# A change to a kernel

A Trainium2 kernel in Tile. Each change is traced through the code before it is run; then its result is given, and at the end why.

## The inputs

From the reference program:

~~~python
D_MODEL = 1024
BATCH = 1
SEQ = 1024
DEPTH = 2
CHUNK = 64
Q_BLOCK = 128
N_MIXERS = 2
N_HEADS = 16
HEAD_DIM = 64
D_ATT = N_HEADS * HEAD_DIM
SSM_GROUP = 16
D_SSM = D_MODEL
N_GROUPS = D_SSM // SSM_GROUP
STATE = 64
_FF_RAW = -(-8 * D_MODEL // 3)
D_FF = -(-_FF_RAW // 256) * 256
N_FOX = (DEPTH + 1) // 2
N_S5 = DEPTH // 2
EPS = 1e-6
DT_MIN = 1e-3
DT_MAX = 1e-1
kernel_name = 'hybrid_fox_s5_sandwich_trunk'
~~~

The reference program's inputs, by name, type and shape:

~~~text
x: float32 [1, 1024, 1024]
fox_w_in: float32 [1, 1024, 4112]
fox_b_f: float32 [1, 16]
fox_q_gain: float32 [1, 64]
fox_k_gain: float32 [1, 64]
fox_w_out: float32 [1, 1024, 1024]
s5_w_in: float32 [1, 1024, 1024]
s5_log_dt: float32 [1, 64]
s5_lam_re: float32 [1, 64, 64]
s5_lam_im: float32 [1, 64, 64]
s5_b_re: float32 [1, 64, 64, 16]
s5_b_im: float32 [1, 64, 64, 16]
s5_c_re: float32 [1, 64, 16, 64]
s5_c_im: float32 [1, 64, 16, 64]
s5_d: float32 [1, 1024]
s5_w_glu: float32 [1, 1024, 1024]
s5_w_out: float32 [1, 1024, 1024]
mix_pre_gain: float32 [2, 1024]
mix_post_gain: float32 [2, 1024]
ffn_pre_gain: float32 [2, 1024]
ffn_post_gain: float32 [2, 1024]
ffn_w_gate: float32 [2, 1024, 2816]
ffn_w_up: float32 [2, 1024, 2816]
ffn_w_down: float32 [2, 2816, 1024]
~~~

## The kernel

This version passes the check below. Parts that the changes do not touch are left out, as marked.

~~~python
import math
from contextlib import ExitStack, nullcontext
import concourse.bass as bass
import concourse.tile as tile
from concourse import mybir
from concourse.masks import make_identity
from concourse._compat import with_exitstack
F32 = mybir.dt.float32
F32R = mybir.dt.float32r
AF = mybir.ActivationFunctionType
ALU = mybir.AluOpType
P = 128
D = 1024
NT = 8
NH = 16
HD = 64
FF = 2816
NF = FF // P
EPS = 1e-6
NEG = -1e30
NPG = 38
LNEXP = 'natural_log_exp_and_others'
MAGIC = 1.5 * 2.0 ** 23
PROJ = (0, 1)
AHEAD = 30
GP = 0
AX = 1.0
LAG = 8
PTB = (2,)
PVB = (3,)
def f32(ap):
    return ap.bitcast(F32)
class Rings:
    def __init__(self, tc, pool, n):
        self.pool, self.n, self.uid, self.r = pool, n, 0, {}
    def set(self, **rings):
        for k, v in rings.items():
            self.r[k] = [list(v), 0]
    def widen(self, ring, pg):
        l, k = self.r[ring][0], self.r[ring][1] % len(self.r[ring][0])
        self.set(**{ring: l[k:k + 1] + [pg] + l[k + 1:] + l[:k]})
    def __call__(self, ring, shape=(P, D), dt=F32):
        r = self.r[ring]
        pg = r[0][r[1] % len(r[0])]
        r[1] += 1
        self.uid += 1
        return self.pool.tile(list(shape), dt, tag=f"p{pg}", name=f"{ring}_{self.uid}")
class Half:
    def __init__(self, parts, hf):
        self.t, self.c = parts, slice(hf * 512, hf * 512 + 512)
    def __getitem__(self, i):
        return self.t[i[1] // 4][:, i[1] % 4, self.c]
class Operands:
    def __init__(self, T):
        self.T, self.F = T, {}
        self.tiles = {n: T.hp.tile([P, 2, 4, 512], F32R, tag="H", name=T.nm(n)) for n in ("B11", "B21", "B22", "T1")}
    def hold(self, n, i):
        if (n, i) not in self.F:
            self.F[n, i] = self.T.R("hold", (P, 4, 256))
        return self.F[n, i]
    def split(self, n, c, src):
        nc, t = self.T.nc, self.tiles[n]
        nc.scalar.copy(t[:, 0, :, c], src)
        nc.vector.tensor_sub(t[:, 1, :, c], src, f32(t[:, 0, :, c]))
    def put(self, xn, tb, banks):
        T, nc = self.T, self.T.nc
        V = nc.vector
        c, h, ch = slice(tb % 4 * P, tb % 4 * P + P), tb % 4 // 2, slice(tb % 2 * P, tb % 2 * P + P)
        ps = []
        for k0 in (0, 4):
# ... lines 71 to 84 left out
    def late(self, n):
        V, F = self.T.nc.vector, self.F
        pages = [[self.T.R("ops", (P, 2, 512), F32R) for _ in range(2)] for _ in range(2)]
        self.tiles[n] = pages
        for h in range(2):
# ... lines 90 to 94 left out
            for kh in range(2):
                s, c = src[:, 2 * kh:2 * kh + 2], slice(h * 256, h * 256 + 256)
                hi, lo = pages[0][kh][:, :, c], pages[1][kh][:, :, c]
                self.T.nc.scalar.copy(hi, s)
                V.tensor_sub(lo, s, f32(hi))
    def __call__(self, n, k):
        t = self.tiles[n]
        if isinstance(t, list):
            return t[0][k // 2][:, k % 2], t[1][k // 2][:, k % 2]
        return t[:, 0, k], t[:, 1, k]
def weave(*streams):
    st = [[g, 0.0, max(t, 1e-6)] for g, t in streams]
    while st:
        s = min(st, key=lambda e: e[1] / e[2])
        try:
            s[1] += next(s[0])
        except StopIteration:
            st.remove(s)
def run(g):
    for _ in g:
        pass
def chain(*gs):
    for g in gs:
        yield from g
class Trunk:
    def __init__(self, ctx, tc, A, out):
        self.tc, self.nc, self.A, self.out = tc, tc.nc, A, out
        nc = self.nc
        mk = lambda name, bufs, **k: ctx.enter_context(tc.tile_pool(name=name, bufs=bufs, **k))
        self.cst = mk("cst", 1)
        self.hp = mk("hp", 4)
        self.pp = mk("pp", 1)
        self.sm = mk("sm", 4)
        self.sq = mk("sq", 1)
        self.ps = mk("ps", 1, space=bass.MemoryType.PSUM).tile([P, 8 * 512], F32, name="ps")
        self.nS, self.slots = 0, (0, 2)
        self.dr = mk("dr", 1, space=bass.MemoryType.DRAM)
        self.uid = 0
        self.R = Rings(tc, self.pp, NPG)
        self.R.set(raw=[0, 1, 2], wh=[3, 4], wl=[5, 6])
        self.B = {}
        c = self.cst
        self.ident = c.tile([P, P], F32, name="ident")
        make_identity(nc, self.ident)
        nc.scalar.preload_act_table_set("sqrt_and_others")
        self.eps = c.tile([P, 1], F32, name="eps")
        nc.vector.memset(self.eps, EPS)
        self.one = c.tile([P, 1], F32, name="one")
        nc.vector.memset(self.one, 1.0)
        self.lsub, self.proj = nc.vector, PROJ
        self.W, self.loaded, self.cut, self.taken, self.done = [], [], [], 0, {None}
    def nm(self, s):
        self.uid += 1
        return f"{s}{self.uid}"
    def S(self, name, shape=(P, D)):
        self.nS += 1
        return self.bank(self.slots[self.nS % len(self.slots)], 2, shape)
    def bank(self, i, n, shape):
        m = 1
        for x in shape[1:]:
            m *= x
        ps = self.ps[:, i * 512:i * 512 + m]
        if len(shape) == 3:
            ps = ps.rearrange("p (a b) -> p a b", b=shape[2])
        elif len(shape) == 4:
            ps = ps.rearrange("p (a b c) -> p a b c", b=shape[2], c=shape[3])
        return ps
    def pb(self, ring, shape=(P, 512)):
        r = self.B.setdefault(ring, [0])
        bank = ring[r[0] % len(ring)]
        r[0] += 1
        return self.bank(4 + bank, 1, shape)
    def small(self, name, shape=(P, 1)):
        return self.sm.tile(list(shape), F32, tag=name, name=self.nm(name))
    def dram(self, name, shape):
        return self.dr.tile(list(shape), F32, tag=name, name=name)
    def bcast(self, v, n, parts=P):
        return bass.AP(tensor=v.tensor, offset=v.offset, ap=[[0, parts], [1, n]])
    def plan(self, *items):
        self.W += items
    def _load(self, i):
        if i < len(self.W) and i == len(self.loaded) and self.W[i][3] in self.done:
            src, shape = self.W[i][:2]
            raw = self.R(self.W[i][5] if len(self.W[i]) > 5 else "raw", shape)
            self.sp = self.nc.sync.dma_start(raw, src)
            self.loaded.append(raw)
    def _cut(self, i):
        if i < len(self.W) and i == len(self.cut) and self.W[i][4] in self.done:
            self._load(i)
            src, shape, rings = self.W[i][:3]
            raw = self.loaded[i]
            if rings is None:
                self.cut.append(raw)
                return
            if callable(rings):
                self.cut.append(rings(raw))
            else:
                h, l = self.R(rings[0], shape, F32R), self.R(rings[1], shape, F32R)
                self.split(h, l, raw)
                self.cut.append((h, l))
            self._load(i + 1)
            self._load(i + 2)
    def split(self, h, l, src):
        with self.tc.high_priority(-100):
            self.nc.scalar.copy(h, src)
            self.lsub.tensor_sub(l, src, f32(h))
    def take(self, ahead=1):
        i = self.taken
        self.taken += 1
        for j in range(i, i + 1 + ahead):
            self._cut(j)
        return self.cut[i]
    def cols(self, W, col):
        return (W[:, col:col + P].rearrange("(k p) n -> p k n", p=P), (P, 8, P), ("wh", "wl"), None, None)
    def rows(self, W, row, rings):
        return (W[row:row + P, :], (P, D), rings, None, None)
    def mm3(self, ps, lh, ll, rh, rl, start, stop):
        mm = self.nc.tensor.matmul
        mm(ps, lh, rh, start=start, stop=False)
        mm(ps, lh, rl, start=False, stop=False)
        mm(ps, ll, rh, start=False, stop=stop)
    def fm(self, ps, w, hT, half, step=4):
        wh, wl = w
        h, l = hT[half]
        for k in range(8):
            self.mm3(ps, wh[:, k, :], wl[:, k, :], h[:, k, :], l[:, k, :], k == 0, k == 7)
            if k % step == step - 1:
                yield 0.65 * step
    def new_hT(self):
        return [tuple(self.hp.tile([P, 8, 512], F32R, tag="H", name=self.nm("hT")) for _ in range(2))
                for _ in range(2)]
    def rstd(self, src, junk, part=None, out=None):
        nc = self.nc
        V = nc.vector
        ss = self.small("ss")
        s = slice(0 if part is None else 512, D)
        nc.scalar.activation(junk[:, s], src[:, s], AF.Square, accum_out=ss)
        if part is not None:
# ... lines 233 to 235 left out
        v, t, rr = self.small("vv"), self.small("tt"), self.small("rr") if out is None else out
        V.tensor_scalar(v, ss, -0.5 / D, -0.5 * EPS, op0=ALU.mult, op1=ALU.add)
        V.reciprocal(rr, rt)
        V.scalar_tensor_tensor(t, rr, v, rr, op0=ALU.mult, op1=ALU.mult)
        V.scalar_tensor_tensor(rr, t, 1.5, rr, op0=ALU.add, op1=ALU.mult)
        return rr
    def norm(self, src, gain, out, pool=False):
        nc = self.nc
        rr = self.rstd(src, out)
        if pool:
            nc.gpsimd.tensor_mul(out, src, gain)
            self.poolop = nc.gpsimd.tensor_scalar(out, out, rr, 1.0, op0=ALU.mult, op1=ALU.mult)
        else:
            nc.vector.scalar_tensor_tensor(out, src, rr, gain, op0=ALU.mult, op1=ALU.mult)
    def to_fm(self, xn, hl, banks):
        nc = self.nc
        for k0 in (0, 4):
            ps = self.pb(banks, (P, 4, P))
            for k in range(4):
                nc.tensor.transpose(ps[:, k, :], xn[:, (k0 + k) * P:(k0 + k + 1) * P], self.ident)
            h, l = hl(k0)
            nc.scalar.copy(h, ps)
            nc.vector.tensor_sub(l, ps, f32(h))
    def hT_dst(self, hT, tb):
        h, l = hT[tb // 4]
        c = (tb % 4) * P
        return lambda k0: (h[:, k0:k0 + 4, c:c + P], l[:, k0:k0 + 4, c:c + P])
    def gain(self, ring, v):
        g = self.R(ring)
        self.nc.sync.dma_start(g, self.bcast(v, D))
        return g
    def fox_setup(self):
        nc, A, c = self.nc, self.A, self.cst
        self.bones = c.tile([P, P], F32R, name="bones")
# ... lines 270 to 272 left out
        self.cmask = c.tile([P, P], F32, name="cmask")
# ... lines 274 to 277 left out
        for nm_, s in (("fox_q_gain", HD ** -0.5), ("fox_k_gain", 1.0)):
            t = c.tile([P, 1], F32, name=nm_ + "c")
# ... lines 280 to 285 left out
        self.bf = c.tile([NH, 1], F32, name="bf")
# ... lines 287 to 289 left out
        raw = self.R("wr", (P, 8, NH))
# ... lines 291 to 296 left out
        nc, R = self.nc, self.R
# ... lines 298 to 300 left out
        for hf in range(2):
# ... lines 302 to 313 left out
    def forget_sum(self):
        nc = self.nc
        z, t1, ones = self.fgt
        nc.scalar.activation(t1, z, AF.Abs)
        nc.scalar.activation(t1, t1, AF.Exp, scale=-1.0)
        nc.scalar.activation(t1, t1, AF.Ln, bias=self.one[0:NH])
        nc.vector.tensor_scalar_mul(z, z, -1.0)
        nc.vector.scalar_tensor_tensor(t1, z, 0.0, t1, op0=ALU.max, op1=ALU.add)
        nc.vector.tensor_tensor_scan(z, ones, t1, 0.0, op0=ALU.mult, op1=ALU.add)
        nc.sync.dma_start(self.negc, z)
    def qk_proj(self, w, hT, hf, st):
        nc = self.nc
        if "p" not in st:
            st["p"] = [self.R(f"p{i}", dt=F32R) for i in st["pages"]]
        ps = self.pb(self.proj)
        yield from self.fm(ps, w, hT, hf)
        X, Y = st[hf] = self.R("pt", (P, 2, 512)), self.R("pt", (P, 2, 512), F32R)
        with self.tc.high_priority(AHEAD):
            nc.scalar.activation(X[:, 0], ps, AF.Square)
            nc.vector.tensor_copy(X[:, 1], ps)
        nc.scalar.copy(Y[:, 0], X[:, 0])
        nc.vector.tensor_sub(Y[:, 1], X[:, 0], f32(Y[:, 0]))
    def qk_norm(self, which, hf, st):
        nc = self.nc
        X, Y = st[hf]
        p2 = self.pb(self.proj)
# ... lines 340 to 365 left out
        def tr(hf):
            p2 = self.pb(self.proj, (P, 4, 2, HD))
            for i in range(4):
                tb = hf * 4 + i
                nc.tensor.transpose(p2[:, i].rearrange("p a b -> p (a b)"), vf[:, tb * P:tb * P + P], self.ident)
            nc.scalar.copy(vt[hf][:, :, :, 0:HD], p2)
            nc.vector.tensor_sub(vt[hf][:, :, :, HD:P], p2, f32(vt[hf][:, :, :, 0:HD]))
        for hf in range(2):
# ... lines 374 to 425 left out
        for hf in range(2):
# ... lines 427 to 442 left out
        def load_bias(h):
            An[h] = self.R("An")
            nc.sync.dma_start(An[h], self.bcast(self.negc[h:h + 1, :], D))
# ... lines 446 to 524 left out
        self.R.set(pt=list(range(25, 29)))
        att = self.attend(c, o)
        held = [next(att)]
        def until(hp):
            while held and held[0][1] <= hp:
                yield held[0][0]
                held.clear()
                for x in att:
                    held.append(x)
                    break
# ... lines 535 to 544 left out
    def pre_out(self, n):
        self.wo_pre = []
        for _ in range(n):
            self.wo_pre.append(self.take())
            yield 2.0
    def out_proj(self, xload, gpost, gpre, x_d, order=range(8), ops=None):
        nc, R = self.nc, self.R
# ... lines 552 to 557 left out
        def after(tb, ps):
            x, y = R("x"), R("y")
            nc.sync.dma_start(x, xload(tb))
            self.norm(ps, g1, y)
            nc.vector.tensor_add(x, x, y)
            nc.sync.dma_start(x_d[:, tb, :], x)
            y = R("y")
            self.norm(x, g2, y)
            return y
        def turn(t, y):
            if ops:
                ops.put(y, t, (0, 1, 2, 3))
            else:
                self.to_fm(y, self.hT_dst(hT, t), (0, 1, 2, 3))
        pend = []
        for tb in order:
# ... lines 574 to 584 left out
    def ffn_plan(self, i, g_d, extra=()):
        A = self.A
# ... lines 587 to 594 left out
        def rows(r):
            return (Wd[r * P:r * P + P, :], (P, D), None, None, None)
        def sums(first, second):
            def cut(raw):
                b = self.cut[-1]
                t, h, l = self.R("t"), self.R("wdh", sh, F32R), self.R("wdl", sh, F32R)
                if second:
                    V.tensor_sub(t[:, hi], b[:, hi], b[:, lo])
                    V.tensor_sub(t[:, lo], raw[:, hi], t[:, hi])
                    V.tensor_sub(t[:, hi], raw[:, lo], t[:, lo])
                else:
                    V.tensor_sub(t[:, lo], raw, b[:, hi])
                    V.tensor_sub(t[:, hi], b[:, hi], b[:, lo])
                self.split(h, l, t.rearrange("p (a c) -> p a c", a=2))
                return h, l
            return cut
        def ga(x, k0=None):
            src = g_d[x][k0].rearrange("p (a c) -> p a c", a=2) if x < 3 else g_d[3][k0:min(k0 + 2, n)].rearrange("k p c -> p k c")
            m = src.shape[1]
            self.plan((src, (P, m, 512), ("gh", "gl"), None, None, "gr"))
# ... lines 615 to 627 left out
    def gate_up(self, B, g_d, beside=iter(()), when=lambda p, s: False):
        nc, R = self.nc, self.R
        V = nc.vector
        n = NF // 2
        raws, S, E, Z, U = {}, {}, {}, {}, {}
        def load(p, m):
            if p < n:
                raws[p, m] = [self.take(0) for _ in range(2)]
        def split(ring, names, key, src):
            if ring == "a2":
                t = R("a2", (P, 2, 4, P), F32R)
                h, l = t[:, 0], t[:, 1]
            else:
                h, l = R("ah", (P, 8, P), F32R), R("al", (P, 8, P), F32R)
            nc.scalar.copy(h, src)
            V.tensor_sub(l, src, f32(h))
            for i, x in enumerate(names):
                s = slice(4 * i, 4 * i + 4)
                E[key + (x,)] = h[:, s], l[:, s]
        def e1(p, m):
            split("a", ("A11", "A12"), (p, m), raws[p, m][0])
        def sa(p, m):
            r1, r2 = raws[p, m]
            t = S[p, m] = R("S", (P, 8, P))
            V.tensor_add(t[:, 0:4], r2[:, 0:4], r2[:, 4:8])
            V.tensor_sub(t[:, 4:8], t[:, 0:4], r1[:, 0:4])
            split("a", ("S1", "S2"), (p, m), t)
        def sb(p, m):
            t, r2 = raws[p, m]
            V.tensor_sub(t[:, 0:4], t[:, 0:4], r2[:, 0:4])
            V.tensor_sub(t[:, 4:8], t[:, 4:8], S.pop((p, m))[:, 4:8])
            split("a", ("S3", "S4"), (p, m), t)
        def e4(p, m):
            split("a2", ("A22",), (p, m), raws.pop((p, m))[1][:, 4:8])
        def mm(p, m, a, b, bank, start):
            h, l = E.pop((p, m, a))
            for k in range(4):
                bh, bl = B(b, k)
                for i, (x, y) in enumerate(((h, bh), (h, bl), (l, bh))):
                    nc.tensor.matmul(bank, x[:, k], y, start=start and k == i == 0, stop=True, skip_group_check=True)
# ... lines 668 to 679 left out
        for p in range(n):
            bank = {(x, m): self.bank(i + m, 1, (P, 512)) for x, i in (("X", p % 2 * 2), ("Y", 4), ("Z", 6)) for m in (0, 1)}
            z = [[R(r) for _ in range(2)] for r in ("s", "up")]
            def silu(m, x, src=None):
                if not m:
                    nc.scalar.activation(x, x if src is None else src, AF.Silu)
            def times(i, c, by=None):
                s, u = z[0][i][:, c], z[1][i][:, c]
                V.tensor_mul(s, s, u if by is None else by)
            for s in range(14):
# ... lines 690 to 692 left out
                X, Y, Q = (bank[i, m] for i in "XYZ")
# ... lines 694 to 742 left out
    def down(self, finish, begin=lambda tb, m: None, beside=iter(()), steps=((),) * 4, extra=0, last=3):
        nc, R = self.nc, self.R
        V = nc.vector
        n = NF // 2
        lo, hi = slice(0, 512), slice(512, 1024)
        m = {tb: R("m") for tb in (4, 5, 6, 7, 0, 1, 2, 3)}
        X, Y = ([self.bank(2 * tb + i, 1, (P, 512)) for tb in range(4)] for i in (0, 1))
        def mm(bank, g, w, j, tb, start):
            t = slice(tb * P, tb * P + P)
            for i, (x, y) in enumerate(((g[0], w[0]), (g[0], w[1]), (g[1], w[0]))):
                nc.tensor.matmul(bank, x[:, j, t], y[:, j], start=start and i == 0, stop=True, skip_group_check=True)
        for ph in range(3):
            for p in range(n):
                g = self.take()
                if ph:
                    self.take()
                w = self.take()
                for tb in range(4):
                    mm(X[tb], g, w, 0, tb, p == ph == 0)
                    mm(Y[tb], g, w, 1, tb, p == 0)
                if ph == 2 and p < extra:
                    self.take()
                if p in steps[ph]:
                    next(beside, None)
            with self.tc.high_priority(AHEAD):
                for tb in range(4):
                    a, b = m[tb], m[4 + tb]
                    if ph == 0:
                        nc.scalar.copy(a[:, lo], X[tb])
                        V.tensor_add(a[:, lo], a[:, lo], Y[tb])
                    elif ph == 1:
                        nc.scalar.copy(a[:, hi], X[tb])
                        V.tensor_copy(b[:, lo], Y[tb])
                    else:
                        nc.scalar.copy(b[:, hi], Y[tb])
                        V.tensor_add(b[:, lo], b[:, lo], X[tb])
                        V.tensor_add(b[:, hi], b[:, hi], X[tb])
        for tb in range(4, 8):
            finish(tb, m[tb])
        js = list(range((n + 1) // 2))
        for i, grp in enumerate([[j] for j in js[:-last]] + [js[-last:]]):
            ops = [(self.take(), self.take()) for j in grp]
            if i in steps[3]:
                next(beside, None)
            for tb in range(4):
                for j, (g, w) in zip(grp, ops):
                    for k in range(min(2, n - 2 * j)):
                        mm(Y[tb], g, w, k, tb, False)
                if len(grp) > 1:
                    with self.tc.high_priority(AHEAD):
                        V.tensor_add(m[tb][:, hi], m[tb][:, hi], Y[tb])
                    finish(tb, m[tb])
            if i == 0:
                for tb in range(4):
                    begin(tb, m[tb])
        run(beside)
    def exp(self, x, out, tmp):
        V = self.nc.vector
# ... lines 801 to 816 left out
    def s5_small(self):
        nc, A, c, R = self.nc, self.A, self.cst, self.R
        V = nc.vector
# ... lines 820 to 822 left out
        def tmp2():
            cnt[0] += 1
            return rw[:, cnt[0] - 1, 0:2]
# ... lines 826 to 840 left out
        def tmp():
            used[0] += 1
            return w[:, used[0] - 1]
        L = [tmp() for _ in range(4)]
# ... lines 845 to 852 left out
        m8 = self.m8 = c.tile([P, 32], F32, name="m8")
# ... lines 854 to 857 left out
        hpi = c.tile([P, 1], F32, name="hpi")
# ... lines 859 to 892 left out
        def powers(X, top):
            n = 1
            while n < top:
                c_ = min(n, top - n)
                self.cmul(X[:, 0, n + 1:n + 1 + c_], X[:, 1, n + 1:n + 1 + c_], X[:, 0, 1:1 + c_], X[:, 1, 1:1 + c_],
                          X[:, 0, n:n + 1].to_broadcast([P, c_, 32]), X[:, 1, n:n + 1].to_broadcast([P, c_, 32]),
                          kk[:, 0, :c_], kk[:, 1, :c_])
                n += c_
# ... lines 901 to 906 left out
        z = self.z = c.tile([P, 2, 32], F32, name="z5")
# ... lines 908 to 920 left out
    def cmul(self, ore, oim, xr, xi, yr, yi, k1, k2):
        tt = self.nc.vector.tensor_tensor
        tt(k1, xr, yr, op=ALU.mult)
        tt(k2, xi, yi, op=ALU.mult)
        tt(ore, k1, k2, op=ALU.subtract)
        tt(k1, xr, yi, op=ALU.mult)
        tt(k2, xi, yr, op=ALU.mult)
        tt(oim, k1, k2, op=ALU.add)
    def s5_params(self):
        nc, A, R = self.nc, self.A, self.R
# ... lines 931 to 935 left out
        nc.vector.tensor_scalar_mul(braw[:, 1], braw[:, 1], -1.0)
        self.bb = R("bb", (P, 2, 32, 16))
        zr, zi = (self.z[:, i, :, None].to_broadcast([P, 32, 16]) for i in range(2))
        self.cmul(self.bb[:, 0], self.bb[:, 1], braw[:, 0], braw[:, 1], zr, zi, kk[:, 0], kk[:, 1])
        craw = [R(f"s5w{i}", (P, 8, 2, HD)) for i in range(2)]
        for i, k in enumerate(("s5_c_re", "s5_c_im")):
            for d in range(2):
                nc.sync.dma_start(craw[i][:, :, d], A[k][0].rearrange("(t g) c p -> (g c) t p", g=8))
        self.cc = R("cc", (P, 2, 32, 16))
        for i in range(2):
            yield
# ... lines 947 to 949 left out
            for d in range(2):
                r = slice(d * 64, d * 64 + 64)
                nc.scalar.copy(self.cc[r, i].rearrange("p (t a) c -> p t a c", t=8),
                               ps[r].rearrange("p t (a b c) -> p t a b c", b=2, c=16)[:, :, :, d])
        yield
        self.T_d, self.rot_d, self.cp_d = (self.dram(n, [8, P, D]) for n in ("T_d", "rot_d", "cp_d"))
        self.KT_d = self.dram("KT_d", [8, 16, D])
        sh, G = (P, 4, 8, 16), nc.gpsimd
        half = [slice(i * 64, i * 64 + 64) for i in range(2)]
        def finish(ch, bp):
            ps = self.S("psT", (P, 4, 2, P))
            for q in range(4):
                for i in range(2):
                    nc.tensor.transpose(ps[:, q, i], bp[:, i, q].rearrange("p j c -> p (j c)"), self.ident)
            T = R("s5w1", (P, D))
            nc.scalar.copy(T, ps.rearrange("p a b c -> p (a b c)"))
            nc.sync.dma_start(self.T_d[ch], T)
        bp = None
        for ch in range(8):
            if ch:
                finish(ch - 1, bp)
            pr = slice(4 * ch, 4 * ch + 4)
            cp, kg = R("s5w0", (P, 4, 2, 8, 16)), R("s5w1", (P, 2, 4, 8, 16))
            for i, op in enumerate((ALU.add, ALU.subtract)):
                G.tensor_tensor(kg[:, 0], self.coef(self.cc, i, pr), self.pwr(0, 0, pr), op=ALU.mult)
                G.tensor_tensor(kg[:, 1], self.coef(self.cc, 1 - i, pr), self.pwr(1, 0, pr), op=ALU.mult)
                for gi in range(2):
                    nc.scalar.copy(self.bs[half[i], :, gi], self.bb[half[gi], i, pr])
                    G.tensor_tensor(cp[half[i], :, gi], kg[half[gi], 0], kg[half[gi], 1], op=op)
            cp = cp.rearrange("p q g t c -> p q g (t c)")
            dd = self.dd
            v = A["s5_d"][0]
# ... lines 982 to 984 left out
            yield
            with self.tc.issue_after(self.sp.ins):
                nc.sync.dma_start(self.cp_d[ch], cp.rearrange("p q g n -> p (q g n)"))
            pk = self.S("psK", (P, 4, P))
            for q in range(4):
                for gi in range(2):
                    nc.tensor.matmul(pk[gi * 64:gi * 64 + 16, q], self.bs[:, q, gi], cp[:, q, gi], start=True, stop=True)
            KT = R("s5w1", (16, 4, 2, P))
            for gi in range(2):
                nc.scalar.copy(KT[:, :, gi], pk[gi * 64:gi * 64 + 16])
            KT = KT.rearrange("p q g n -> p (q g) n")
            G.tensor_add(KT[:, :, 0:16], KT[:, :, 0:16], dd)
            nc.sync.dma_start(self.KT_d[ch], KT.rearrange("p g n -> p (g n)"))
            bp, k = R("s5w0", (P, 2, 4, 8, 16)), R("s5w1", (P, 2, 4, 8, 16))
            self.prod(G, bp[:, 0], self.coef(self.bb, 0, pr), self.pwr(0, 1, pr), self.coef(self.bb, 1, pr),
                      self.pwr(1, 1, pr), ALU.subtract, k[:, 0])
            self.prod(G, bp[:, 1], self.coef(self.bb, 0, pr), self.pwr(1, 1, pr), self.coef(self.bb, 1, pr),
                      self.pwr(0, 1, pr), ALU.add, k[:, 1])
            yield
        finish(7, bp)
    def s5_rot(self):
        R, sh, V = self.R, (P, 4, 8, 16), self.nc.vector
        for ch in range(8):
            pr = slice(4 * ch, 4 * ch + 4)
            rot, k = R("s5w0", sh[:1] + (2,) + sh[1:]), R("s5w1", sh[:1] + (2,) + sh[1:])
            def e1(i):
                return self.R1[:, i, :, pr].rearrange("p n a -> p a n")[:, :, None, :].to_broadcast(sh)
            def e2(i):
                return self.R2[:, i, :, pr].rearrange("p n a -> p a n")[:, :, :, None].to_broadcast(sh)
            self.prod(V, rot[:, 0], e1(0), e2(0), e1(1), e2(1), ALU.subtract, k[:, 0])
            self.prod(V, rot[:, 1], e1(0), e2(1), e1(1), e2(0), ALU.add, k[:, 1])
            yield
            with self.tc.issue_after(self.sp.ins):
                self.nc.sync.dma_start(self.rot_d[ch], rot.rearrange("p i a b c -> p (i a b c)"))
    def pwr(self, i, o, pr):
        return self.pw[:, i, o:o + 8, pr].rearrange("p n a -> p a n")[:, :, :, None].to_broadcast((P, 4, 8, 16))
    def coef(self, X, i, pr):
        return X[:, i, pr, None, :].to_broadcast((P, 4, 8, 16))
    def prod(self, eng, out, x1, y1, x2, y2, op, k):
        eng.tensor_tensor(out, x1, y1, op=ALU.mult)
        eng.tensor_tensor(k, x2, y2, op=ALU.mult)
        eng.tensor_tensor(out, out, k, op=op)
    def s5_tables(self, ch):
        R, dma = self.R, self.nc.sync.dma_start
        T, rot = R("T", (P, 4, 2, P)), R("rot", (P, 2, 4, P))
        dma(T.rearrange("p a b c -> p (a b c)"), self.T_d[ch])
        dma(rot.rearrange("p a b c -> p (a b c)"), self.rot_d[ch])
        self.tab[ch] = [T, rot]
        yield
        cp = R("cp", (P, 4, 2, P))
        dma(cp.rearrange("p a b c -> p (a b c)"), self.cp_d[ch])
        self.tab[ch].append(cp)
        if ch < 3:
            self.M.append(R("M", (P, 8, P)))
            self.nc.gpsimd.memset(self.M[ch], 0.0)
        M, KT = self.M[ch % 3], self.KT_d[ch].rearrange("p (g n) -> p g n", n=P)
        for j in range(8):
            s = 7 - j
            dma(M[j * 16:j * 16 + 16, :, s * 16:], KT[:, :, 0:P - s * 16])
    def s5_states(self, ch):
        nc, R = self.nc, self.R
        V = nc.vector
        T, rot = self.tab[ch][:2]
        cs, sn = rot[:, 0], rot[:, 1]
        ps = self.S("psu", (P, 8, P))
        with self.in_turn():
# ... lines 1051 to 1055 left out
        E = [self.pb((0, 1), (P, 4, P)) for _ in range(2)]
        with self.in_turn():
            for q in range(4):
                for gi in range(2):
                    r = slice(gi * 64, gi * 64 + 64)
                    for i in range(2):
                        self.pe = nc.tensor.matmul(E[i][r, q], T[:, q, i, r], u[:, 2 * q + gi], start=True, stop=True)
        yield 3.4
        Z, k = R("Z", (P, 2, 4, P)), R("k", (P, 2, 4, P))
# ... lines 1065 to 1076 left out
        S = R("S5", (P, 4, 2, P))
        V.memset(S[:, :, :, 0:1], 0.0)
        a, b_ = slice(0, P - 1), slice(1, P)
        for i, op in enumerate((ALU.subtract, ALU.add)):
            W = R("W", (P, 2, 4, P))
            V.tensor_mul(W[:, 0, :, a], cs[:, :, a], k[:, i, :, a])
            V.tensor_mul(W[:, 1, :, a], sn[:, :, a], k[:, 1 - i, :, a])
            for gi in range(2):
                r, r2 = slice(i * 64, i * 64 + 64), slice(gi * 64, gi * 64 + 64)
                nc.gpsimd.tensor_tensor(S[r, :, gi, b_], W[r2, 0, :, a], W[r2, 1, :, a], op=op)
        self.st[ch] = u, S
        yield 0.1
    def in_turn(self):
        return self.tc.issue_after(self.pe.ins) if self.pe else nullcontext()
    def s5_out(self, ch, yT):
        nc, R = self.nc, self.R
        cp, M = self.tab[ch][2], self.M[ch % 3]
        u, S = self.st[ch]
        Y = R("Y", (P, 8, P))
        py = [self.pb((2, 3), (P, 4, P)) for _ in range(2)]
        for gi in range(2):
            with self.in_turn():
                for q in range(4):
                    nc.tensor.matmul(py[gi][:, q], u[:, 2 * q + gi], M[:, 2 * q + gi], start=True, stop=False)
                    self.pe = nc.tensor.matmul(py[gi][:, q], S[:, q, gi], cp[:, q, gi], start=False, stop=True)
            nc.scalar.activation(Y.rearrange("p t (q g c) -> p g q t c", g=2, c=16)[:, gi],
                                 py[gi].rearrange("p q (t c) -> p q t c", c=16), AF.Gelu_apprx_tanh)
            yield 2.6
        yield 0.1
        ps = self.S("psY", (P, 8, P))
        with self.in_turn():
            for t in range(8):
                self.pe = nc.tensor.transpose(ps[:, t], Y[:, t], self.ident)
        for hf in range(2):
            h, l = yT[hf]
            src = ps[:, hf * 4:hf * 4 + 4].rearrange("p a b -> p (a b)")
            nc.scalar.copy(h[:, ch], src)
            self.last = nc.vector.tensor_sub(l[:, ch], src, f32(h[:, ch]))
        yield 0.9
    def s5_w_in_cut(self, k):
        def cut(raw):
            if k == 0:
                self.wi5 = self.new_hT()
            for hf in range(2):
                h, l = self.wi5[hf]
                s = raw[:, hf * 512:hf * 512 + 512]
                self.nc.scalar.copy(h[:, k], s)
                self.nc.gpsimd.tensor_sub(l[:, k], s, f32(h[:, k]))
        return cut
    def s5_in(self, tb, x, rr):
        nc = self.nc
        h, l = self.R("ih", (P, 8, P), F32R), self.R("il", (P, 8, P), F32R)
        for k0 in (0, 4):
            ps = self.pb((0, 1, 2, 3), (P, 4, P))
            for k in range(4):
                nc.tensor.transpose(ps[:, k], x[:, (k0 + k) * P:(k0 + k + 1) * P], self.ident)
            for k in range(4):
                g = self.g5[:, k0 + k:k0 + k + 1]
                nc.scalar.activation(h[:, k0 + k], ps[:, k], AF.Copy, scale=g)
            for k in range(4):
                g = self.g5[:, k0 + k:k0 + k + 1]
                nc.vector.scalar_tensor_tensor(l[:, k0 + k], ps[:, k], g, f32(h[:, k0 + k]), op0=ALU.mult,
                                               op1=ALU.subtract)
        for hf in range(2):
            wh, wl = self.wi5[hf]
            pu = self.bank(2 * hf + tb % 2, 1, (P, 512))
            for k in range(8):
                self.mm3(pu, h[:, k], l[:, k], wh[:, k], wl[:, k], k == 0, k == 7)
            for c in range(4):
                u, p = self.U[4 * hf + c][:, :, 7 - tb], pu[:, c * P:c * P + P].rearrange("p (g c) -> p g c", c=16)
                if c % 2:
                    nc.scalar.activation(u, p, AF.Copy, scale=rr)
                else:
                    nc.vector.tensor_scalar_mul(u, p, rr)
            yield
    def s5_mix(self, fill):
        parts = [], []
        yT = [tuple(Half(p, hf) for p in parts) for hf in range(2)]
        st = {ch: self.s5_states(ch) for ch in range(2)}
        self.slots = (0,)
        def step(d, ch, n=1):
            for _ in range(n):
                if ch in d:
                    next(d[ch], None)
        tab = {ch: self.s5_tables(ch) for ch in range(1, 8)}
        def fills(n):
            for _ in range(n):
                next(fill, None)
        step(st, 0, 3)
        fills(1)
        step(tab, 1)
        fills(1)
        step(tab, 1)
        step(st, 0, 8)
        step(st, 1, 2)
        for ch in range(8):
            if ch in (0, 2):
                for p in parts:
                    p.append(self.hp.tile([P, 4, D], F32R, tag="H", name=self.nm("yT")))
            out = self.s5_out(ch, yT)
            step(st, ch + 1)
            if ch == 7:
                with self.in_turn():
                    next(gl)
            if ch == 0:
                fills(1)
                step(tab, 2)
                fills(1)
                step(tab, 2)
            next(out)
            if ch == 2:
                run(fill)
                self.slots = (0, 2)
            if ch + 2 < 8:
                st[ch + 2] = self.s5_states(ch + 2)
                step(st, ch + 2)
            next(out)
            step(tab, ch + 3)
            step(st, ch + 1)
            if ch == 1:
                fills(2)
            if ch == 2:
                self.R.set(raw=[23, 24])
                self.done.add("glu")
                self._load(self.taken)
                self._load(self.taken + 1)
            if ch == 5:
                gl = self.glu_start(yT)
                next(gl)
            step(st, ch + 2)
            step(st, ch + 1)
            next(out, None)
            next(out, None)
            step(tab, ch + 3)
        return yT
    def glu_start(self, yT):
        self.R.set(wh=[19, 20], wl=[21, 22])
        self.glu0 = {}
        def start(f, ps):
            w = self.take(1 - f)
            self.glu0[f] = [(p, self.fm(p, w, yT, hf, 2)) for hf, p in enumerate(ps)]
            for _ in range(2):
                for p, g in self.glu0[f]:
                    next(g)
        ps = self.S("pglu", (P, 2, 512))
        self.slots = (2 - self.slots[self.nS % 2],)
        start(0, [ps[:, 0], ps[:, 1]])
        yield
        for p, g in self.glu0[0]:
            next(g)
        start(1, [self.pb((0, 1)) for _ in range(2)])
        yield
    def glu(self, yT, gs_d):
        nc, R = self.nc, self.R
        self.slots = (0, 2)
        R.set(wh=[4, 3], wl=[6, 5])
        self.wo_pre = []
        for f in range(8):
            w = self.take() if f not in self.glu0 else None
            gt = R("gt" if f < 7 else "gtk")
            if f >= 1:
                self.wo_pre.append(self.take())
            for hf in range(2):
                s = slice(hf * 512, hf * 512 + 512)
                ps, g = self.glu0[f][hf] if f in self.glu0 else (self.pb((0, 1, 2, 3)), None)
                run(g or self.fm(ps, w, yT, hf))
                sg = R("sg5", (P, 512))
                nc.scalar.activation(sg, ps, AF.Sigmoid)
                h, l = yT[hf]
                with self.tc.issue_after(self.last.ins):
                    nc.vector.tensor_add(gt[:, s], f32(h[:, f]), f32(l[:, f]))
                nc.vector.tensor_mul(gt[:, s], gt[:, s], sg)
            if f < 7:
                nc.sync.dma_start(gs_d[f * P:f * P + P, :], gt)
                if f == 6:
                    self.done.add("gs6")
            else:
                self.lastk = gt.rearrange("p (a b) -> p a b", b=P)
        self.done.add("gs")
@with_exitstack
def trunk(ctx: ExitStack, tc: tile.TileContext, A, out):
    T = Trunk(ctx, tc, A, out)
    nc, R = T.nc, T.R
# ... lines 1260 to 1264 left out
    def wo(W, k):
        return T.rows(W, k * P, ("woh", "wol"))
    def act_plan(src, name, order=range(8)):
        def cut(tb):
            def f(raw):
                h, l = R("wh", (P, 8, P), F32R), R("wl", (P, 8, P), F32R)
                T.split(h[:, 0:7], l[:, 0:7], raw)
                T.split(h[:, 7], l[:, 7], T.lastk[:, tb])
                return h, l
            return f
        return [(src[0:7 * P, tb * P:tb * P + P].rearrange("(k p) n -> p k n", p=P), (P, 7, P), cut(tb), name + "6",
                  name) for tb in order]
    for hp in range(8):
        if hp == 0:
            T.plan(*(T.cols(Wi, j * D) for j in range(3)))
        it = [[T.cols(Wi, j * D + (hp + 1) * P) for j in (1, 0, 2)]] if hp < 7 else []
        if hp:
            it.insert(GP, [T.cols(Wi, 3 * D + (hp - 1) * P)])
        for x in it:
            T.plan(*x)
    turns = (0, 4, 1, 5, 2, 6, 3, 7)
    act = act_plan(og_d, "og", turns)
    wos = [wo(A["fox_w_out"][0], k) for k in range(8)]
    T.plan(*wos[:4], T.cols(Wi, 3 * D + 7 * P), act[0], *wos[4:], *act[1:])
    g_d = [[T.dram(f"g{i}{x}_d", [NF // 2, P, D if x < 3 else 512]) for x in range(4)] for i in range(2)]
    T.ffn_plan(0, g_d[0], [T.rows(A["s5_w_in"][0], k * P, T.s5_w_in_cut(k)) for k in range(8)])
    for f in range(8):
        T.plan(T.cols(A["s5_w_glu"][0], f * P)[:3] + (("glu",) * 2 if f == 0 else (None,) * 2))
        if f >= 1:
            T.plan(wo(A["s5_w_out"][0], f - 1))
    act = act_plan(gs_d, "gs", turns)
    T.plan(act[0], wo(A["s5_w_out"][0], 7), *act[1:])
    T.ffn_plan(1, g_d[1])
    OUTR = dict(woh=rg(7, 15), wol=rg(15, 23), x=[23, 24], y=[25, 26, 27], gn=[28, 29, 30])
    OUT0 = dict(x=[23, 24], y=[25, 26, 27],
                gn=[21, 22], ogk=[32])
    R.set(pw=[29], R1=[30], R2=[31], s5t0=[34], s5t1=[32], s5t2=[33], s5w0=[28], s5w1=[32], fx=[4, 17], fj=[6],
          ih=[7, 13, 14, 17, 27, 19, 21, 23], il=[10, 16, 15, 18, 3, 20, 22, 24], U=[8, 9, 11, 12, 0, 1, 2, 5], bb=[34],
          cc=[33], cp=[34, 13, 17], T=[33, 7, 14], M=[30, 16, 18], rot=[29, 10, 15], u=[25, 8, 9], Z=[4], k=[6],
          S5=[26, 11, 3], Y=[27], W=[28, 32], gt=[31, 32], sg5=[33], gtk=[34])
    R.set(**{f"p{i}": [i] for i in [*range(7, 15), 35]}, vt=rg(15, 19), pth=rg(19, 22), ptl=rg(22, 25), pt=rg(25, 29) + [23, 24], An=[29, 30], Pt=[31, 32],
          o=[33, 34], x=[15, 16, 17, 18, 22, 13], y=[30, 12, 14], gn=[33], wf=[34], wr=[32], fg=[19, 20, 21])
    x0 = A["x"][0]
    hT = T.new_hT()
    g0 = []
    def first_norm(tbs, banks):
        for tb in tbs:
            T.norm(xs[tb], g0[0], ys[tb], tb % 2 == 1)
            T.to_fm(ys[tb], T.hT_dst(hT, tb), banks)
            yield 1.0
    xs, ys = {}, {}
    for tb in range(8):
        xs[tb], ys[tb] = R("x"), R("y")
        nc.sync.dma_start(xs[tb], x0[tb * P:tb * P + P, :])
        if tb == 0:
            g0.append(T.gain("gn", A["mix_pre_gain"][0]))
        if tb == 3:
            T._load(0)
            T._load(1)
    T.fox_setup()
    run(first_norm(range(0, 4), (0, 1, 2, 3)))
    T.fox(hT, og_d, first_norm(range(4, 8), (2, 3)), OUT0)
    xr = x0.rearrange("(p b) d -> p b d", b=8)
    R.set(hold=[28, 30, 31, 34, 36, 37], t1=[20])
    B = T.out_proj(lambda tb: xr[:, tb, :], A["mix_post_gain"][0], A["ffn_pre_gain"][0], x1_d, turns, Operands(T))
    orr = out[0].rearrange("(p b) d -> p b d", b=8)
    gp = []
    ys = {}
    def fin0(tb, m):
        if not gp:
            gp.append(T.gain("s", A["ffn_post_gain"][0]))
        x = R("fx")
        nc.sync.dma_start(x, x1_d[:, tb, :])
        rr = T.rstd(m, R("fj"))
        nc.vector.scalar_tensor_tensor(m, m, rr, gp[0], op0=ALU.mult, op1=ALU.mult)
        nc.vector.tensor_add(m, x, m)
        nc.sync.dma_start(x2_d[:, tb, :], m)
        ys[tb] = m, T.rstd(m, R("fj"), out=T.rr5[:, tb:tb + 1])
    R.widen("raw", 14)
    R.set(ops=rg(7, 14) + [19] + rg(15, 19), ah=[3, 4, 20], al=[5, 6, 21], a2=[36, 37], S=[23, 24], s=[25, 26, 27],
          up=[22, 35], gr=[7, 8])
    T.slots = (4,)
    first = {0: (8, 10, 12), 1: (5, 6, 8, 9, 10, 12)}
    T.gate_up(B, g_d[0], T.s5_params(), lambda p, s: s in first.get(p, (5, 12)))
    T.slots = (0, 2)
    R.set(t=[15, 16], gh=[9, 37, 3], gl=[10, 36, 18], wdh=[11, 12, 35], wdl=[13, 5, 29], m=rg(19, 27), s=[27])
    T.down(fin0, beside=T.s5_rot(), steps=((0, 1, 3, 4, 6, 7), (), (2, 5, 8), ()), extra=8)
    T.U = [R("U", (P, 8, 8, 16)) for _ in range(8)]
    T.tab, T.st, T.M, T.pe = {}, {}, [], None
    ins = [T.s5_in(tb, *ys[tb]) for tb in (4, 5, 6, 7, 0, 1, 2, 3)]
    run(T.s5_tables(0))
    for tb in range(8):
        next(ins[tb])
        if tb >= LAG:
            next(ins[tb - LAG])
    yT = T.s5_mix(next(i) for i in ins[8 - LAG:])
    R.set(raw=[0, 1, 2], **OUTR)
    T.glu(yT, gs_d)
    R.set(hold=[31, 32, 33, 35, 36, 37], t1=[30])
    B = T.out_proj(lambda tb: x2_d[:, tb, :], A["mix_post_gain"][1], A["ffn_pre_gain"][1], x3_d, turns, Operands(T))
    R.widen("raw", 14)
    R.set(ops=rg(7, 14) + [19] + rg(15, 19), ah=[3, 4, 20], al=[5, 6, 21], a2=[22, 28], S=[23, 24, 25], s=[26, 27, 29],
          up=[30, 34, 31], gr=[32, 33])
    T.gate_up(B, g_d[1])
    R.set(t=[15, 16], gh=[35, 36, 37], gl=[7, 8, 9], wdh=rg(10, 13) + [17],
          wdl=[13, 18, 21, 34], m=rg(22, 30), x=[3, 4, 20, 19], y=[5, 6], y4=[5, 6, 15, 16], j=[31], s=[30])
    gp1, part = [], {}
    def begin1(tb, m):
        y, sp = R("y4"), T.sq.tile([P, 1], F32, tag=f"sq{tb}", name=T.nm("sq"))
        nc.gpsimd.tensor_mul(y[:, 0:512], m[:, 0:512], gp1[0][:, 0:512])
        nc.scalar.activation(R("j")[:, 0:512], m[:, 0:512], AF.Square, accum_out=sp)
        x = R("x")
        nc.sync.dma_start(x, x3_d[:, tb, :])
        part[tb] = x, y, sp
    def fin1(tb, m):
        if not gp1:
            gp1.append(T.gain("s", A["ffn_post_gain"][1]))
        x, y, sp = part.get(tb) or (R("x"), R("y"), None)
        if sp is None:
            nc.sync.dma_start(x, x3_d[:, tb, :])
        c = slice(0 if sp is None else 512, D)
        (nc.vector if tb == 3 else nc.gpsimd).tensor_mul(y[:, c], m[:, c], gp1[0][:, c])
        rr = T.rstd(m, R("j"), sp)
        for s in (slice(0, 512), slice(512, D)) if tb == 3 else (slice(0, D),):
            nc.vector.scalar_tensor_tensor(x[:, s], y[:, s], rr, x[:, s], op0=ALU.mult, op1=ALU.add)
            nc.sync.dma_start(orr[:, tb, s], x[:, s])
    T.down(fin1, begin1)
_INS = ['x', 'fox_w_in', 'fox_b_f', 'fox_q_gain', 'fox_k_gain', 'fox_w_out', 's5_w_in', 's5_log_dt', 's5_lam_re',
        's5_lam_im', 's5_b_re', 's5_b_im', 's5_c_re', 's5_c_im', 's5_d', 's5_w_glu', 's5_w_out', 'mix_pre_gain',
        'mix_post_gain', 'ffn_pre_gain', 'ffn_post_gain', 'ffn_w_gate', 'ffn_w_up', 'ffn_w_down']
_OUTS = [((1, 1024, 1024), 'float32')]
def kernel(**inputs):
# ... lines 1397 to 1403 left out
    for name in _INS:
        a = _np.ascontiguousarray(inputs[name])
        arrays[f"in_{name}_dram"] = a
        args[name] = nc.dram_tensor(f"in_{name}_dram", a.shape, _mybir.dt.from_np(a.dtype), kind="ExternalInput").ap()
    outs = []
    for i, (shape, dtype) in enumerate(_OUTS):
        dt = _mybir.dt.from_np(_np.dtype(dtype))
        outs.append(nc.dram_tensor(f"out_{i}_dram", shape, dt, kind="ExternalOutput").ap())
# ... lines 1412 to 1416 left out
~~~

## The check

Each version is built for the chip and then run in the instruction-level simulator with its race detector on. The run must end, and the outputs must be finite and agree with the reference within bounds. A version can fail by a data race, a semaphore race, a deadlock, NaN or inf, wrong values, a read of memory that it has not written, or a refusal by the build. The simulator fills memory that was never written with NaN and refuses most reads of bytes that still belong to an earlier tile. Tile gives a tile its slot at its first write; tiles of one tag take their slots in the order in which the code first writes them, while other ready work may be reordered; a deadlock over slots is found when the kernel is built.

## Change 1, to the kernel above

~~~diff
--- before.py
+++ after.py
@@ -25,7 +25,6 @@
 AHEAD = 30
 GP = 0
 AX = 1.0
-LAG = 8
 PTB = (2,)
 PVB = (3,)
 def f32(ap):
@@ -1123,7 +1122,7 @@
                 self.nc.scalar.copy(h[:, k], s)
                 self.nc.gpsimd.tensor_sub(l[:, k], s, f32(h[:, k]))
         return cut
-    def s5_in(self, tb, x, rr):
+    def s5_in(self, tb, x, rr, cuts):
         nc = self.nc
         h, l = self.R("ih", (P, 8, P), F32R), self.R("il", (P, 8, P), F32R)
         for k0 in (0, 4):
@@ -1137,13 +1136,14 @@
                 g = self.g5[:, k0 + k:k0 + k + 1]
                 nc.vector.scalar_tensor_tensor(l[:, k0 + k], ps[:, k], g, f32(h[:, k0 + k]), op0=ALU.mult,
                                                op1=ALU.subtract)
-        for hf in range(2):
-            wh, wl = self.wi5[hf]
-            pu = self.bank(2 * hf + tb % 2, 1, (P, 512))
+        for a, b in zip(cuts, cuts[1:]):
+            wh, wl = self.wi5[a // 512]
+            s = slice(a % 512, a % 512 + b - a)
+            pu = self.bank(2 * (a > 0) + tb % 2, 1, (P, b - a))
             for k in range(8):
-                self.mm3(pu, h[:, k], l[:, k], wh[:, k], wl[:, k], k == 0, k == 7)
-            for c in range(4):
-                u, p = self.U[4 * hf + c][:, :, 7 - tb], pu[:, c * P:c * P + P].rearrange("p (g c) -> p g c", c=16)
+                self.mm3(pu, h[:, k], l[:, k], wh[:, k, s], wl[:, k, s], k == 0, k == 7)
+            for c in range(a // P, b // P):
+                u, p = self.U[c][:, :, 7 - tb], pu[:, c * P - a:c * P - a + P].rearrange("p (g c) -> p g c", c=16)
                 if c % 2:
                     nc.scalar.activation(u, p, AF.Copy, scale=rr)
                 else:
@@ -1165,8 +1165,9 @@
         step(st, 0, 3)
         fills(1)
         step(tab, 1)
-        fills(1)
+        fills(2)
         step(tab, 1)
+        fills(2)
         step(st, 0, 8)
         step(st, 1, 2)
         for ch in range(8):
@@ -1185,6 +1186,8 @@
                 step(tab, 2)
             next(out)
             if ch == 2:
+                fills(2)
+            if ch == 4:
                 run(fill)
                 self.slots = (0, 2)
             if ch + 2 < 8:
@@ -1193,10 +1196,10 @@
             next(out)
             step(tab, ch + 3)
             step(st, ch + 1)
-            if ch == 1:
-                fills(2)
+            if ch in (1, 2, 3):
+                fills((3, 1, 2)[ch - 1])
             if ch == 2:
-                self.R.set(raw=[23, 24])
+                self.R.set(raw=[15, 12])
                 self.done.add("glu")
                 self._load(self.taken)
                 self._load(self.taken + 1)
@@ -1299,9 +1302,9 @@
     OUT0 = dict(x=[23, 24], y=[25, 26, 27],
                 gn=[21, 22], ogk=[32])
     R.set(pw=[29], R1=[30], R2=[31], s5t0=[34], s5t1=[32], s5t2=[33], s5w0=[28], s5w1=[32], fx=[4, 17], fj=[6],
-          ih=[7, 13, 14, 17, 27, 19, 21, 23], il=[10, 16, 15, 18, 3, 20, 22, 24], U=[8, 9, 11, 12, 0, 1, 2, 5], bb=[34],
-          cc=[33], cp=[34, 13, 17], T=[33, 7, 14], M=[30, 16, 18], rot=[29, 10, 15], u=[25, 8, 9], Z=[4], k=[6],
-          S5=[26, 11, 3], Y=[27], W=[28, 32], gt=[31, 32], sg5=[33], gtk=[34])
+          ih=[7, 13, 14, 17, 27, 19, 21, 23], il=[16, 10, 18, 15, 3, 20, 22, 24], U=[8, 9, 11, 12, 0, 1, 2, 5], bb=[34],
+          cc=[33], cp=[34, 37, 13], T=[33, 35, 14], M=[30, 16, 18], rot=[29, 36, 10], u=[25, 8, 9], Z=[4], k=[6],
+          S5=[26, 11, 17], Y=[7], W=[28, 32], gt=[31, 32], sg5=[33], gtk=[34])
     R.set(**{f"p{i}": [i] for i in [*range(7, 15), 35]}, vt=rg(15, 19), pth=rg(19, 22), ptl=rg(22, 25), pt=rg(25, 29) + [23, 24], An=[29, 30], Pt=[31, 32],
           o=[33, 34], x=[15, 16, 17, 18, 22, 13], y=[30, 12, 14], gn=[33], wf=[34], wr=[32], fg=[19, 20, 21])
     x0 = A["x"][0]
@@ -1351,13 +1354,11 @@
     T.down(fin0, beside=T.s5_rot(), steps=((0, 1, 3, 4, 6, 7), (), (2, 5, 8), ()), extra=8)
     T.U = [R("U", (P, 8, 8, 16)) for _ in range(8)]
     T.tab, T.st, T.M, T.pe = {}, {}, [], None
-    ins = [T.s5_in(tb, *ys[tb]) for tb in (4, 5, 6, 7, 0, 1, 2, 3)]
+    ins = {tb: T.s5_in(tb, *ys[tb], (0, 512, 1024) if tb > 3 else (0, 256, 512, 768, 1024)) for tb in range(8)}
     run(T.s5_tables(0))
-    for tb in range(8):
+    for tb in (4, 5, 6, 7, 0, 1, 2, 3):
         next(ins[tb])
-        if tb >= LAG:
-            next(ins[tb - LAG])
-    yT = T.s5_mix(next(i) for i in ins[8 - LAG:])
+    yT = T.s5_mix(next(ins[tb]) for tb in (4, 0, 1, 2, 3, 5, 6, 7, 0, 1, 2, 3, 0, 1, 2, 3))
     R.set(raw=[0, 1, 2], **OUTR)
     T.glu(yT, gs_d)
     R.set(hold=[31, 32, 33, 35, 36, 37], t1=[30])
~~~

### Trace

1. The diff, hunk by hunk.
 - `LAG` is removed; its only users in the driver loop go too.
 - `s5_in` takes `cuts`: column pieces of `wi5`, PSUM bank `2 * (a > 0) + tb % 2`, width `b - a`, evacuated into `U[c]` for `c` in `a//P..b//P`.
 - `s5_mix`: fills become 1, 2, 2 before the loop; then 1+1 at ch 0, 3 at ch 1, 2+1 at ch 2, 2 at ch 3, and `run(fill)` plus `slots = (0, 2)` at ch 4.
 - The raw ring at ch 2 becomes `[15, 12]` (was `[23, 24]`).
 - Page rings change: `il`, `cp`, `T`, `rot`, third `S5` page 17, `Y` page 7.
 - Driver: `ins` is a dict, tb 0–3 in four pieces, tb 4–7 in two; the fill order is 4,0,1,2,3,5,6,7,0,1,2,3,0,1,2,3.

2. Piece arithmetic. For cuts (0,256,512,768,1024) the slices of `wi5[a // 512]` are 0:256, 256:512, 0:256, 256:512; for a=768, `a % 512` = 256. `pu[:, c*P - a ...]` with a=768 and c=6,7 gives columns 0 and 128, inside 256. Each matmul output is at most 512 fp32 in one bank, as the Trainium skill's PSUM page requires. Each group opens with `k == 0` and closes before another opens in that bank in PE order. Legal.

3. Does the fill list exhaust every generator? tb 4–7 have two yields, one taken first and one in the fill. tb 0–3 have four, one first and three in the fill. 4 + 12 = 16 entries. The counts 5, 2, 3, 3, 2 reach 15 by the end of ch 3, and `run(fill)` does the last at ch 4. Consistent.

4. Is each `U[ch]` complete before `s5_states(ch)` starts? The lines that read it are left out; the earliest possible read is the first step. U0 and U1 are whole after the first round. U2 and U3 are whole after fill 5, before the loop, and states(2) begins in ch 0. U4 and U5 need fill 12: the `fills(2)` at ch 2 makes 10 into 12 just ahead of `st[4]`. U6 and U7 need fill 16: `run(fill)` at ch 4 precedes `st[6]`. No unwritten read.

5. Banks. During the fills `slots` stays `(0,)`, so `S` uses banks 0 and 1, `pb` uses 4–7, and fills use 2 and 3, or 0 and 1 for first pieces only. `slots` widens after `run(fill)` at ch 4. Closed.

6. Weight tiles against yT in `hp` (4 buffers). `wi5[0]` is last read in fill 5, before the first `s5_out` writes pair one. Pair two is indexed by `i[1] // 4`, so it is first written in the last part of out(4), which is traced after `run(fill)`. Closed.

7. Page reuse from `ih`/`il`. Draw order is 4,5,6,7,0,1,2,3, so tb4: 7/16, tb5: 13/10, tb6: 14/18, tb7: 17/15, tb0: 27/3, tb1: 19/20, tb2: 21/22, tb3: 23/24. M(1) on 16 and Y on 7 follow fill 1. T(1), rot(1), cp(1) are on 35, 36, 37, last used by the feed-forward stage. rot(2) on 10 follows fill 6; cp(2) on 13 and M(2) on 18 follow fill 7.

8. T(2) on page 14 is traced after fill 6, but tb6 (page 14) is read last in fill 7. Is this a cycle? Fill 7 is matmuls from `h`, `l`, `wi5` into bank 2, then copies into U4–U7; none of it needs T(2), and no `in_turn` edge covers it. The load waits for its slot while fill 7 is scheduled as other ready work. No cycle; a delay only.

9. S5 third page 17 holds tb7's `ih`, released after fill 8 in ch 1; fill 8 waits on nothing that needs S(2). `wh=[19, 20]`, `wl=[21, 22]` at `glu_start` (ch 5) follow fills 14 and 15. Closed.

10. The raw ring `[15, 12]`: are those pages free at ch 2? Page 15 is tb7's `il`, released after fill 8. Page 12 is U3, consumed by states(3), which begins in ch 1. So the loads themselves can start.

11. Who follows on page 15? The plan order is c0, c1, wo0, c2, wo1, …, since `if f >= 1: T.plan(wo(..., f - 1))`. At ch 2, `_load(self.taken)` puts c0 on 15 and the next call puts c1 on 12. At ch 5 `start(0, ...)` calls `take(1)`: `_cut(c0)` ends with `_load(i + 2)`, which loads wo0 on the third draw, page 15. `_cut(c1)` then loads c2 on page 12. `start(1, ...)` calls `take(0)` and loads nothing new. So wo0's raw rows sit on page 15.

12. After `s5_mix`, `R.set(raw=[0, 1, 2], **OUTR)` installs `woh=rg(7, 15), wol=rg(15, 23)` with both cursors at 0. `rg` is defined on a line left out; its uses, such as `m=rg(19,27)` for eight tiles, show a page range, so the first `wol` page is 15. `loaded` still holds wo0's old tile.

13. In `glu`, f = 0 takes nothing. At f = 1 the first `self.take()` reaches `_cut(wo0)`: `h, l = self.R("woh", ...), self.R("wol", ...)` gives h on 7 and l on 15. `split` then issues `self.nc.scalar.copy(h, src)` and `self.lsub.tensor_sub(l, src, f32(h))`, where `src` is raw on page 15. `pp` has one buffer per tag. The subtraction is the first write of `l`, so it must have the slot p15. That slot is released only when every reader of raw is done, and this subtraction is one of those readers. The instruction waits on itself.

14. Could reordering dissolve it, as in step 8? No: there the late reader was a different, ready instruction; here reader and first writer are the same instruction. Before the change raw wo0 was on 23, outside 7–22, so the edge is new. c2 on 12 is split into `wh=[4, 3]`, `wl=[6, 5]`, and shows no such clash.

15. Forecast: fill counts, U order, banks and the weight tiles hold. The certain fault, on any schedule, is the `wol` page 15 drawn for wo0 while its own source occupies page 15. The expected result is a slot deadlock found at build, before any simulation.

Verdict before the run: it deadlocks (chance of passing: 4 in 100).

### Result

The version deadlocked.

~~~text
DeadlockException: Deadlock detected!
Tile wol_1490_14615 (needed by I-14617, InstTensorTensor from kernel.py::199) is waiting for a slot of tag 'p15' of pool 'pp' (bufs=1); all of that tag's slots are held by raw_1471_14393.
Tile x_1575_15355 (needed by I-15357, InstDMACopy from kernel.py::559) is waiting for a slot of tag 'p23' of pool 'pp' (bufs=1); all of that tag's slots are held by x_1559_15150.
Tile x_1581_15455 (needed by I-15457, InstDMACopy from kernel.py::559) is waiting for a slot of tag 'p24' of pool 'pp' (bufs=1); all of that tag's slots are held by x_1567_15252.
Tile raw_1612_15902 (needed by I-15903, InstDMACopy from kernel.py::178) is waiting for a slot of tag 'p14' of pool 'pp' (bufs=1); all of that tag's slots are held by woh_1551_15084.
Tile wh_1562_15180 (needed by I-15184, InstTensorCopy from kernel.py::198) is waiting for a slot of tag 'p4' of pool 'pp' (bufs=1); all of that tag's slots are held by wh_1548_15076.
Tile raw_1580_15391 (needed by I-15392, InstDMACopy from kernel.py::178) is waiting for a slot of tag 'p0' of pool 'pp' (bufs=1); all of that tag's slots are held by raw_1556_15096.
Tile raw_1572_15288 (needed by I-15289, InstDMACopy from kernel.py::178) is waiting for a slot of tag 'p2' of pool 'pp' (bufs=1); all of that tag's slots are held by raw_1553_15088.
Tile wh_1570_15282 (needed by I-15284, InstTensorCopy from kernel.py::198) is waiting for a slot of tag 'p3' of pool 'pp' (bufs=1); all of that tag's slots are held by wh_1554_15090.
Tile raw_1586_15491 (needed by I-15492, InstDMACopy from kernel.py::178) is waiting for a slot of tag 'p1' of pool 'pp' (bufs=1); all of that tag's slots are held by raw_1564_15186.
If the tiles on a line above must be live at the same time, raise bufs= for their tag or give some of them another tag.
  line 1413, in kernel: with _tile.TileContext(nc) as tc:
~~~

## Trying a fix

Step 13 found it: `wol_1490_14615`, first written by I-14617, needs `p15`, held by its own source `raw_1471_14393`. The draw parity of `raw=[15, 12]` causes this. Swapping the pages moves `wo0` to 12, outside its own 7 and 15, and keeps both early pages.

~~~diff
--- before.py
+++ after.py
@@ -1200,5 +1200,5 @@
                 fills((3, 1, 2)[ch - 1])
             if ch == 2:
-                self.R.set(raw=[15, 12])
+                self.R.set(raw=[12, 15])
                 self.done.add("glu")
                 self._load(self.taken)
~~~

The draws become c0 on 12, c1 on 15, `wo0` on 12 and c2 on 15. The first `wol` now waits for the split of c2, which is traced later but writes pages 4 and 6 and needs nothing from `wo0`. It can run as other ready work, so no cycle remains. The risks are that wait and a hidden fault after the build; the later message lines look like consequences of the stalled projection. Chance of passing: 82 in 100.

The patched version passed the check.

The patched version passes the check, though it was not run on a chip. The patch cures the fault: `wo0`'s source no longer shares a page with its own output, and the column pieces, fills and page rings stay. Its price is that the first `wol` write now waits for the split of c2, and c0 waits for `U3`'s page. Rotating `wol` in `OUTR` to start past 15 is another place, untested.

## Why change 1 failed

A slot of a single-buffer tag is freed only after the last use of the tile in it. An instruction that reads that tile and is the first write of the next one there can therefore never start. A wait on a different instruction that is free to run can end. Before the change the early raw ring lay on 23 and 24, outside both `woh=rg(7, 15)` and `wol=rg(15, 23)`.

On a chip. The build stops while the instructions are being ordered, so no program exists and nothing reaches a chip.

The trace in hindsight. The forecast was right. Steps 11 to 13 decided it.

Steps 4, 10 and 12 rested on left-out lines (`s5_states`, `rg`); the result bears out `wol` starting at 15. The distinction in step 14 also fits the patched version, where the first `wol` waits for another instruction and the build completes.

To carry over. When a ring is moved to new single-buffer pages, find the next tile drawn on each of those pages, through any later reset of the rings, and check that no use of the earlier tile is the first write of the next one, or waits for that write through other instructions.
